# A change to a kernel

A Trainium2 kernel in Tile. Each change is traced through the code before it is run; then its result is given, and at the end why.

## The inputs

From the reference program:

~~~python
D_MODEL = 1024
BATCH = 1
SEQ = 1024
DEPTH = 1
HEAD_DIM = 64
N_Q_HEADS = 8
N_KV_HEADS = 2
GROUP = N_Q_HEADS // N_KV_HEADS
ATTN_WIDTH = N_Q_HEADS * HEAD_DIM
KV_WIDTH = N_KV_HEADS * HEAD_DIM
WINDOW = 128
BLOCK = 128
ROT_DIM = HEAD_DIM // 4
ROPE_THETA = 500000.0
CONV_WIDTH = D_MODEL - ATTN_WIDTH
CONV_K = 3
PROJ_WIDTH = ATTN_WIDTH + 2 * KV_WIDTH + 3 * CONV_WIDTH
MIX_WIDTH = ATTN_WIDTH + CONV_WIDTH
N_KEYS = 128
N_EXPERTS = N_KEYS * N_KEYS
PEER_HEADS = 8
PEER_QDIM = 256
PEER_HALF = PEER_QDIM // 2
PEER_TOPK = 16
PEER_CHUNK = 128
DN_ALPHA = (2.0 * DEPTH) ** 0.25
DN_BETA = (8.0 * DEPTH) ** -0.25
LN_EPS = 1e-5
kernel_name = "hymba_swa_sink_shortconv_peer_deepnorm"
_drawn_inputs = setup_inputs
def setup_inputs(seed: int = 0) -> dict:
    key = jax.random.key(seed)
    ks = jax.random.split(key, 20)
    f32 = jnp.float32
    nrm = lambda k, shape, scale: jax.random.normal(k, shape, f32) * scale
    x = jax.random.normal(ks[0], (BATCH, SEQ, D_MODEL), f32)
    offs = jax.random.randint(ks[1], (BATCH, 1), 0, 1024, dtype=jnp.int32)
    positions = (jnp.arange(SEQ, dtype=jnp.int32)[None, :] + offs).astype(jnp.int32)
    return {
        "x": x,
        "positions": positions,
        "w_in": nrm(ks[2], (DEPTH, D_MODEL, PROJ_WIDTH), D_MODEL ** -0.5),
        "b_in": nrm(ks[3], (DEPTH, PROJ_WIDTH), 0.02),
        "attn_sinks": nrm(ks[4], (DEPTH, N_Q_HEADS), 0.5),
        "conv_w": nrm(ks[5], (DEPTH, CONV_K, CONV_WIDTH), CONV_K ** -0.5),
        "w_out": nrm(ks[6], (DEPTH, MIX_WIDTH, D_MODEL), MIX_WIDTH ** -0.5 * DN_BETA),
        "b_out": nrm(ks[7], (DEPTH, D_MODEL), 0.02),
        "ln1_g": 1.0 + nrm(ks[8], (DEPTH, D_MODEL), 0.02),
        "ln1_b": nrm(ks[9], (DEPTH, D_MODEL), 0.02),
        "w_pq": nrm(ks[10], (DEPTH, D_MODEL, PEER_HEADS * PEER_QDIM), D_MODEL ** -0.5),
        "sub_keys1": nrm(ks[11], (DEPTH, N_KEYS, PEER_HALF), PEER_HALF ** -0.5),
        "sub_keys2": nrm(ks[12], (DEPTH, N_KEYS, PEER_HALF), PEER_HALF ** -0.5),
        "u_experts": nrm(ks[13], (DEPTH, N_EXPERTS, D_MODEL), D_MODEL ** -0.5),
        "v_experts": nrm(ks[14], (DEPTH, N_EXPERTS, D_MODEL), (PEER_HEADS * PEER_TOPK) ** -0.5 * DN_BETA),
        "ln2_g": 1.0 + nrm(ks[15], (DEPTH, D_MODEL), 0.02),
        "ln2_b": nrm(ks[16], (DEPTH, D_MODEL), 0.02),
    }
def setup_inputs(seed=0):
    import zlib
    import numpy as np
    out = dict(_drawn_inputs(seed))
    spreads = {}
    factors = {'b_in': 4.243,
     'attn_sinks': 8.0,
     'b_out': 3.563,
     'ln1_g': 2.957,
     'ln1_b': 2.812,
     'sub_keys1': 2.698,
     'sub_keys2': 2.703,
     'u_experts': 2.924,
     'ln2_g': 2.865,
     'ln2_b': 2.858}
    for name, (base, spread) in spreads.items():
        noise = np.random.default_rng([zlib.crc32(name.encode()), seed]).standard_normal(out[name].shape)
        drawn = base * np.exp(spread * noise) if base else spread * noise
        out[name] = __import__('jax').numpy.asarray(drawn.astype(out[name].dtype))
    for name, factor in factors.items():
        out[name] = (out[name] * factor).astype(out[name].dtype)
    return out
~~~

## The kernel

This version passes the check below.

~~~python
import math
from contextlib import ExitStack
import numpy as np
import concourse.bacc as bacc
import concourse.bass as bass
import concourse.tile as tile
from concourse import mybir
from concourse.bass_utils import run_bass_kernel_spmd
from concourse.masks import make_identity
from concourse._compat import with_exitstack
F32 = mybir.dt.float32
F32R = mybir.dt.float32r
F16 = mybir.dt.float16
BF16 = mybir.dt.bfloat16
I32 = mybir.dt.int32
U32 = mybir.dt.uint32
AF = mybir.ActivationFunctionType
ALU = mybir.AluOpType
AX = mybir.AxisListType
PS = bass.MemoryType.PSUM
DR = bass.MemoryType.DRAM
P = 128
T = 1024
D = 1024
NJ = D // P
NB = T // P
HD = 64
NQH = 8
NH = 8
TOPK = 16
ROT = 16
ALPHA = 2.0 ** 0.25
EPS = 1e-5
NEG = -1.0e30
LOW = -3.0e38
MAGIC = 12582912.0
INV_FREQ = [float(np.float32(500000.0 ** (-i / ROT))) for i in range(0, ROT, 2)]
GROUPS = [[0, 1], [2, 3], [4, 5], [6, 7]]
DENSE = [0, 1, 2, 3, 4]
ROWS = [5, 6, 7]
D0 = DENSE[0]
ND = len(DENSE)
TD = ND * P
HALVES = [256, TD - 256] if TD > 512 else [TD]
NMAX = max(len(g) for g in GROUPS) * P
NC = 128
QUAD = 4
TG = 32
OT = 8
HB = 64
GSCALE = 2.0 ** 15
NGATHER = 4
TK = 6
ORDER = (0, 1)
AHEAD = 8
NW = 5
WIDTH = [TOPK // (a + 1) for a in range(TOPK)]
START = [sum(WIDTH[:a]) for a in range(TOPK)]
NCAND = sum(WIDTH)
def _pieces(value, bits, count):
    out = []
    for i in range(count - 1):
        m, e = math.frexp(value)
        p = math.ldexp(math.floor(m * 2 ** bits), e - bits)
        out.append(p)
        value -= p
    out.append(float(np.float32(value)))
    return out
@with_exitstack
def block_kernel(ctx: ExitStack, tc: tile.TileContext, d, out):
    nc = tc.nc
    act = nc.scalar.activation
    V = nc.vector
    G = nc.gpsimd
    const = ctx.enter_context(tc.tile_pool(name="const", bufs=1))
    dram = ctx.enter_context(tc.tile_pool(name="dram", bufs=1, space=DR))
    keep = ctx.enter_context(tc.tile_pool(name="keep", bufs=1))
    h1d = dram.tile([NB, P, D], F32, name="h1d")
    hTd = dram.tile([2, P, NJ, TD], F32, name="hTd")
    gd = dram.tile([TD // TG, P, NC, TG], F32, name="gd")
    ident = const.tile([P, P], F32, name="ident")
    make_identity(nc, ident)
    idx, gw, e12 = {}, {}, {}
    def layer_norm(o, src, par, small, sums=None):
        s = small.tile([P, 8], F32, name="lnst", bufs=2)
        junk = small.tile([P, D], F16, name="junk")
        if sums is None:
            act(junk, src, AF.Copy, accum_out=s[:, 0:1])
        else:
            V.tensor_reduce(s[:, 0:1], sums, axis=AX.X, op=ALU.add)
        V.tensor_scalar(s[:, 1:2], s[:, 0:1], -1.0 / D, None, op0=ALU.mult)
        act(junk, src, AF.Square, bias=s[:, 1:2], accum_out=s[:, 2:3])
        V.tensor_scalar(s[:, 3:4], s[:, 2:3], 1.0 / D, EPS, op0=ALU.mult, op1=ALU.add)
        act(s[:, 4:5], s[:, 3:4], AF.Sqrt)
        V.reciprocal(s[:, 5:6], s[:, 4:5])
        V.tensor_tensor(s[:, 6:7], s[:, 5:6], s[:, 5:6], op=ALU.mult)
        V.tensor_tensor(s[:, 6:7], s[:, 6:7], s[:, 3:4], op=ALU.mult)
        V.tensor_scalar(s[:, 6:7], s[:, 6:7], -0.5, 1.5, op0=ALU.mult, op1=ALU.add)
        V.tensor_tensor(s[:, 5:6], s[:, 5:6], s[:, 6:7], op=ALU.mult)
        V.scalar_tensor_tensor(o, src, s[:, 1:2], par[0], op0=ALU.add, op1=ALU.mult)
        V.scalar_tensor_tensor(o, o, s[:, 5:6], par[1], op0=ALU.mult, op1=ALU.add)
    def split(dh, dl, src, eng=nc.vector):
        act(dh, src, AF.Copy)
        eng.tensor_tensor(dl, src, dh.bitcast(F32), op=ALU.subtract)
    ln2d = d["lnp"].rearrange("(o a) e -> o a e", o=1)
    tk = ctx.enter_context(tc.tile_pool(name="tk", bufs=1))
    with ExitStack() as s1:
        p1 = s1.enter_context(tc.tile_pool(name="p1", bufs=1))
        gb = s1.enter_context(tc.tile_pool(name="gb", bufs=1))
        p2 = s1.enter_context(tc.tile_pool(name="p2", bufs=1))
        pk = s1.enter_context(tc.tile_pool(name="pk", bufs=2, space=PS))
        pm = s1.enter_context(tc.tile_pool(name="pm", bufs=2, space=PS))
        pt = s1.enter_context(tc.tile_pool(name="pt", bufs=2, space=PS))
        bias = p1.tile([P, 26], F32, name="bias")
        nc.sync.dma_start(bias, d["bias"])
        def topk16(vals, inds, src, scr, n):
            V.max(vals[:, 0:8], src)
            V.max_index(inds[:, 0:8], vals[:, 0:8], src)
            V.match_replace(scr[:, :n], vals[:, 0:8], src, LOW)
            V.max(vals[:, 8:16], scr[:, :n])
            V.max_index(inds[:, 8:16], vals[:, 8:16], scr[:, :n])
        def tree(m, o):
            V.tensor_tensor(m[:, :, 0:8], m[:, :, 0:8], m[:, :, 8:16], op=ALU.add)
            V.tensor_tensor(m[:, :, 0:4], m[:, :, 0:4], m[:, :, 4:8], op=ALU.add)
            V.tensor_tensor(m[:, :, 0:2], m[:, :, 0:2], m[:, :, 2:4], op=ALU.add)
            V.tensor_tensor(o, m[:, :, 0], m[:, :, 1], op=ALU.add)
        def gates_of_all(tb, e1, e2, g):
            f3 = gb.tile([P, 3, P], F32, name="f3")
            ei = gb.tile([P, P], I32, name="ei")
            V.tensor_copy(f3[:, 0], e1.rearrange("p h k -> p (h k)"))
            V.tensor_copy(ei, e2.rearrange("p h k -> p (h k)"))
            V.tensor_scalar(ei, ei, 7, None, op0=ALU.bitwise_and)
            V.tensor_copy(f3[:, 2], ei)
            V.tensor_tensor(f3[:, 1], e2.rearrange("p h k -> p (h k)"), f3[:, 2], op=ALU.subtract)
            tp = pk.tile([P, 4, P], F32, name="pk")
            for i in range(3):
                nc.tensor.transpose(tp[:, i], f3[:, i], ident)
            nc.tensor.transpose(tp[:, 3], g.rearrange("p h k -> p (h k)"), ident)
            iT = gb.tile([P, 5, P], F16, name="iT", bufs=2)
            act(iT[:, 0:3], tp[:, 0:3], AF.Copy)
            act(iT[:, 3], tp[:, 3], AF.Copy, scale=GSCALE)
            V.scalar_tensor_tensor(iT[:, 4], tp[:, 3], GSCALE, iT[:, 3], op0=ALU.mult, op1=ALU.subtract)
            def wide(o, i, n, step, t0):
                wshp = [P, n, HB // OT, OT]
                V.tensor_tensor(o.rearrange("p n (a t) -> p n a t", t=OT),
                                iT[:, i, t0:t0 + HB].rearrange("p (a t) -> p a t", t=OT)[:, None].to_broadcast(wshp),
                                keys[:, 0:n * step:step, None, :].to_broadcast(wshp), op=ALU.is_equal)
            shp = [P, P, OT]
            for t0 in range(0, P, TG):
                if t0 % HB == 0:
                    da = gb.tile([P, 16, HB], F16, name="da")
                    wide(da, 1, 16, 8, t0)
                    db = gb.tile([P, 3, 8, HB], F16, name="db")
                    wide(db[:, 0], 2, 8, 1, t0)
                    for i in (1, 2):
                        V.tensor_tensor(db[:, i], db[:, 0], iT[:, 2 + i, None, t0:t0 + HB].to_broadcast([P, 8, HB]),
                                        op=ALU.mult)
                st = [gb.tile([P, NC // 2, TG], F32, name="st", bufs=3) for _ in range(2)]
                for t1 in range(t0, t0 + TG, OT):
                    ts = slice(t1, t1 + OT)
                    td = slice(t1 % HB, t1 % HB + OT)
                    def mk(name):
                        return tk.tile(shp, F16, name=name, tag="dec", bufs=4)
                    o1, oh, ol = mk("o1"), mk("oh"), mk("ol")
                    V.tensor_tensor(o1, iT[:, 0, None, ts].to_broadcast(shp), keys, op=ALU.is_equal)
                    for o, i in ((oh, 1), (ol, 2)):
                        V.tensor_tensor(o.rearrange("p (a b) t -> p a b t", b=8),
                                        da[:, :, None, td].to_broadcast([P, 16, 8, OT]),
                                        db[:, i, None, :, td].to_broadcast([P, 16, 8, OT]), op=ALU.mult)
                    for t2 in range(0, OT, 4):
                        ps = pk.tile([P, 4, P], F32, name="pk")
                        for t in range(4):
                            nc.tensor.matmul(ps[:, t], oh[:, :, t2 + t], o1[:, :, t2 + t], start=True, stop=False)
                            nc.tensor.matmul(ps[:, t], ol[:, :, t2 + t], o1[:, :, t2 + t], start=False, stop=True)
                        tt = t1 - t0 + t2
                        for z in range(2):
                            act(st[z][:, :, tt:tt + 4].rearrange("p n t -> p t n"),
                                ps[:, :, z * 64:(z + 1) * 64], AF.Copy, scale=1.0 / GSCALE)
                    yield
                for z in range(2):
                    nc.sync.dma_start(gd[((tb - D0) * P + t0) // TG, :, z * 64:(z + 1) * 64], st[z])
        def product_keys(tb, v16, i16):
            cand = tk.tile([P, NH, NCAND], F32, name="cand")
            for a in range(8):
                w = WIDTH[a]
                V.tensor_tensor(cand[:, :, START[a]:START[a] + w], v16[:, 1, :, 0:w],
                                v16[:, 0, :, a:a + 1].to_broadcast([P, NH, w]), op=ALU.add)
            V.tensor_tensor(cand[:, :, START[8]:], v16[:, 0, :, 8:16],
                            v16[:, 1, :, 0:1].to_broadcast([P, NH, 8]), op=ALU.add)
            sc = tk.tile([P, NH, TOPK], F32, name="sc")
            pi = tk.tile([P, NH, TOPK], U32, name="pi")
            scr = tk.tile([P, P], F32, name="scr2", bufs=2)
            for h in range(NH):
                topk16(sc[:, h], pi[:, h], cand[:, h], scr, NCAND)
                if h % 2:
                    yield
            g = (keep if tb in ROWS else tk).tile([P, NH, TOPK], F32, name=f"g{tb}" if tb in ROWS else "g")
            V.tensor_tensor(g, sc, sc[:, :, 0:1].to_broadcast([P, NH, TOPK]), op=ALU.subtract)
            act(g, g, AF.Exp)
            gs = tk.tile([P, NH], F32, name="gs")
            V.tensor_reduce(gs, g, axis=AX.X, op=ALU.add)
            V.reciprocal(gs, gs)
            V.tensor_tensor(g, g, gs[:, :, None].to_broadcast([P, NH, TOPK]), op=ALU.mult)
            pf = tk.tile([P, NH, TOPK], F16, name="pf")
            V.tensor_copy(pf, pi)
            fi = tk.tile([P, 2, NH, TOPK], F16, name="fi")
            V.tensor_copy(fi, i16)
            df = tk.tile([P, 2, NH, TOPK], F16, name="df")
            V.tensor_copy(df[:, :, :, 0:1], fi[:, :, :, 0:1])
            V.tensor_tensor(df[:, :, :, 1:], fi[:, :, :, 1:], fi[:, :, :, :-1], op=ALU.subtract)
            e1 = tk.tile([P, NH, TOPK], F16, name="e1")
            e2 = tk.tile([P, NH, TOPK], F16, name="e2")
            HH = NH // 2
            for q in range(2):
                hs = slice(q * HH, (q + 1) * HH)
                shp = [P, HH, TOPK, TOPK]
                def mk(name):
                    return tk.tile(shp, F16, name=name, tag="dec", bufs=4)
                x1, x2 = mk("x1"), mk("x2")
                act(x1, df[:, 0, hs, :, None].to_broadcast(shp), AF.Copy)
                act(x2, df[:, 1, hs, :, None].to_broadcast(shp), AF.Copy)
                ge = mk("ge")
                V.tensor_tensor(ge, pf[:, hs, None, :].to_broadcast(shp), thr[:, None].to_broadcast(shp), op=ALU.is_ge)
                V.tensor_tensor(x1, x1, ge, op=ALU.mult)
                tree(x1, e1[:, hs])
                yield
                V.tensor_tensor(ge, ge, dst[:, None].to_broadcast(shp), op=ALU.mult)
                b = tk.tile([P, HH, TOPK], F16, name="b")
                tree(ge, b)
                V.tensor_tensor(b, pf[:, hs], b, op=ALU.subtract)
                yield
                g2 = mk("g2")
                V.tensor_tensor(g2, b[:, :, None, :].to_broadcast(shp), rnk[:, None].to_broadcast(shp), op=ALU.is_ge)
                V.tensor_tensor(x2, x2, g2, op=ALU.mult)
                tree(x2, e2[:, hs])
                yield
            e12[tb] = (e1, e2)
            gw[tb] = g
            if tb in ROWS:
                ef = tk.tile([P, NH, TOPK], F32, name="ef")
                V.scalar_tensor_tensor(ef, e1, 128.0, e2, op0=ALU.mult, op1=ALU.add)
                ix = keep.tile([P, NH * TOPK], I32, name=f"ix{tb}")
                V.tensor_copy(ix, ef.rearrange("p h k -> p (h k)"))
                idx[tb] = ix
            else:
                yield from gates_of_all(tb, e1, e2, g)
        NM = NMAX
        kT = p1.tile([P, 2, P + NM], F32, name="kT")
        utail = p1.tile([P, 4, 2], F32, name="utail")
        V.memset(utail, 0.0)
        vprev = None
        best = {}
        side = iter(())
        loads = []
        def weights(c):
            raw = p2.tile([P, NJ, P], F32, name="raw", tag="raw", bufs=3)
            loads.append(nc.sync.dma_start(raw, d["wall"][c]))
            wh = p2.tile([P, NJ, P], F32R, name="wh", bufs=2)
            wl = p2.tile([P, NJ, P], F32R, name="wl", bufs=2)
            split(wh, wl, raw, G)
            return wh, wl
        def project(c, mov, n, w=None):
            wh, wl = w or weights(c)
            ps = pm.tile([P, 512], F32, name="mm")
            mh, ml = mov
            for j in range(NJ):
                for i, (w, m) in enumerate(((wh, mh), (wh, ml), (wl, mh))):
                    nc.tensor.matmul(ps[:, :n], w[:, j], m[:, j, :n], start=(j == 0 and i == 0),
                                     stop=(j == NJ - 1 and i == 2))
            next(side, None)
            if c % 3:
                for _ in range(1):
                    next(side, None)
            return ps
        def spans(gi):
            blocks = GROUPS[gi]
            return blocks, len(blocks), len(blocks) * P, blocks[0] * P
        def rows_in(gi):
            blocks, nb, n, t0 = spans(gi)
            first = weights(0)
            xh = p2.tile([P, NJ, NM], F32R, name="xh", tag="T", bufs=4)
            xl = p2.tile([P, NJ, NM], F32R, name="xl", tag="T", bufs=4)
            for j in range(0, NJ, 2):
                raw = p2.tile([P, 2, NM], F32, name="rawx", tag="raw", bufs=3)
                nc.sync.dma_start(raw[:, :, :n], d["xT"][:, j:j + 2, t0:t0 + n])
                split(xh[:, j:j + 2, :n], xl[:, j:j + 2, :n], raw[:, :, :n])
            qkv = p1.tile([P, nb, 768], F32, name="qkv", tag="qkv")
            for c in range(6):
                ps = project(c, (xh, xl), n, None if c else first)
                cT = p2.tile([P, NM], F32, name="cT", bufs=2)
                act(cT[:, :n], ps[:, :n], AF.Identity, bias=bias[:, c:c + 1])
                tp = pt.tile([P, 4, P], F32, name="tp")
                for b in range(nb):
                    nc.tensor.transpose(tp[:, b], cT[:, b * P:(b + 1) * P], ident)
                act(qkv[:, :, c * P:(c + 1) * P], tp[:, :nb], AF.Copy)
            return xh, xl, qkv
        def scores(gi, b, qkv):
            tb = GROUPS[gi][b]
            if b == 0 and gi:
                last = P * len(GROUPS[gi - 1])
                V.tensor_copy(kT[:, :, 0:P], kT[:, :, last:last + P])
            qk = qkv[:, b, 0:640].rearrange("p (h e) -> p h e", e=HD)
            ra = p1.tile([P, 10, ROT], F32, name="ra", bufs=2)
            rb = p1.tile([P, 10, ROT], F32, name="rb", bufs=2)
            V.tensor_tensor(ra, qk[:, :, 0:ROT], cs[:, tb:tb + 1].to_broadcast([P, 10, ROT]), op=ALU.mult)
            V.tensor_tensor(rb, qk[:, :, 0:ROT], sn[:, tb:tb + 1].to_broadcast([P, 10, ROT]), op=ALU.mult)
            V.tensor_tensor(qk[:, :, 0:8], ra[:, :, 0:8], rb[:, :, 8:16], op=ALU.subtract)
            V.tensor_tensor(qk[:, :, 8:16], ra[:, :, 8:16], rb[:, :, 0:8], op=ALU.add)
            kd = p1.tile([P, 2, 2, HD], F32, name="kd", bufs=2)
            V.tensor_copy(kd, qk[:, 8:10, None].to_broadcast([P, 2, 2, HD]))
            vn = p1.tile([P, P], F32, name="vn", bufs=3)
            V.tensor_copy(vn, qkv[:, b, 640:768])
            tp = pt.tile([P, 4, P], F32, name="tp")
            for c in range(4):
                nc.tensor.transpose(tp[:, c], qkv[:, b, c * P:(c + 1) * P], ident)
            qT = p1.tile([P, 4, P], F32, name="qT")
            act(qT, tp, AF.Copy, scale=HD ** -0.5)
            tp = pt.tile([P, 4, P], F32, name="tp")
            for c in range(2):
                nc.tensor.transpose(tp[:, c], kd[:, c].rearrange("p a e -> p (a e)"), ident)
            act(kT[:, :, (b + 1) * P:(b + 2) * P], tp[:, 0:2], AF.Copy)
            first = tb == 0
            k0 = P if first else 0
            nk = 2 * P - k0
            nm = p1.tile([P, NQH], F32, name="nm", bufs=2)
            den = p1.tile([P, NQH], F32, name="den", bufs=2)
            S = []
            for hp in range(2):
                s = p1.tile([P, 4, nk], F32, name="S", tag="t4k", bufs=TK)
                sp = [pm.tile([P, 2, 256], F32, name=f"sp{z}", tag="sp", bufs=2) for z in range(2)]
                for z in range(2):
                    nc.tensor.matmul(sp[z][:, :, :nk], identb, maskb[:, None, k0:].to_broadcast([P, 2, nk]),
                                     start=True, stop=False)
                for hh in range(2):
                    pr = 2 * hp + hh
                    for z in range(2):
                        zs = slice(z * HD, (z + 1) * HD)
                        nc.tensor.matmul(sp[z][:, hh, :nk], qT[zs, pr], kT[zs, pr // 2, b * P + k0:(b + 2) * P],
                                         start=False, stop=(hh == 1))
                h0 = 4 * hp
                for z in range(2):
                    V.tensor_reduce(nm[:, h0 + z:h0 + 4:2], sp[z][:, :, :nk], axis=AX.X, op=ALU.max, negate=True)
                V.tensor_tensor(nm[:, h0:h0 + 4], nm[:, h0:h0 + 4], nsinks[:, h0:h0 + 4], op=ALU.min)
                for z in range(2):
                    for hh in range(2):
                        h4 = 2 * hh + z
                        act(s[:, h4], sp[z][:, hh, :nk], AF.Exp, bias=nm[:, h0 + h4:h0 + h4 + 1],
                            accum_out=den[:, h0 + h4:h0 + h4 + 1])
                S.append(s)
            se = p1.tile([P, NQH], F32, name="se", bufs=2)
            V.tensor_tensor(se, sinks, nm, op=ALU.add)
            act(se, se, AF.Exp)
            V.tensor_tensor(den, den, se, op=ALU.add)
            V.reciprocal(den, den)
            return S, den, vn, k0, nk
        def values(b, y, S, den, vn, k0, nk):
            nonlocal vprev
            yh, yl = y
            po = pm.tile([P, NQH, HD], F32, name="po", tag="sp", bufs=2)
            for hp in range(2):
                pT = p1.tile([P, 4, nk], F32, name="pT", tag="t4k", bufs=TK)
                for hh in range(2):
                    tp = pt.tile([P, 2, nk], F32, name="tp")
                    for z in range(2):
                        for kk in range(0, nk, P):
                            nc.tensor.transpose(tp[:, z, kk:kk + P], S[hp][:, 2 * hh + z, kk:kk + P], ident)
                    act(pT[:, 2 * hh:2 * hh + 2], tp, AF.Copy)
                for h4 in range(4):
                    h = 4 * hp + h4
                    vs = slice((h // 4) * HD, (h // 4 + 1) * HD)
                    for kk in range(0, nk, P):
                        vt = vn if kk == nk - P else vprev
                        nc.tensor.matmul(po[:, h], pT[:, h4, kk:kk + P], vt[:, vs],
                                         start=(kk == 0), stop=(kk == nk - P))
            vprev = vn
            ya = p1.tile([P, NQH, HD], F32, name="ya")
            V.tensor_tensor(ya, po, den[:, :, None].to_broadcast([P, NQH, HD]), op=ALU.mult)
            tp = pt.tile([P, 4, P], F32, name="tp")
            for c in range(4):
                nc.tensor.transpose(tp[:, c], ya[:, 2 * c:2 * c + 2].rearrange("p a e -> p (a e)"), ident)
            split(yh[:, 0:4, b * P:(b + 1) * P], yl[:, 0:4, b * P:(b + 1) * P], tp)
        def conv(gi, c, x, y):
            blocks, nb, n, t0 = spans(gi)
            xh, xl = x
            yh, yl = y
            pc = project(10 + c, (xh, xl), n)
            gc = p2.tile([P, NM], F32, name="cT", bufs=2)
            act(gc[:, :n], pc[:, :n], AF.Identity, bias=bias[:, 10 + c:11 + c])
            px = project(14 + c, (xh, xl), n)
            u = p1.tile([P, NM + 2], F32, name="u")
            V.tensor_copy(u[:, 0:2], utail[:, c])
            V.scalar_tensor_tensor(u[:, 2:n + 2], px[:, :n], bias[:, 14 + c:15 + c], gc[:, :n],
                                   op0=ALU.add, op1=ALU.mult)
            V.tensor_copy(utail[:, c], u[:, n:n + 2])
            cv = p1.tile([P, NM], F32, name="cv")
            act(cv[:, :n], u[:, 0:n], AF.Copy, scale=convw[:, c, 0:1])
            for t in (1, 2):
                V.scalar_tensor_tensor(cv[:, :n], u[:, t:t + n], convw[:, c, t:t + 1], cv[:, :n],
                                       op0=ALU.mult, op1=ALU.add)
            pg = project(6 + c, (xh, xl), n)
            V.scalar_tensor_tensor(cv[:, :n], pg[:, :n], bias[:, 6 + c:7 + c], cv[:, :n],
                                   op0=ALU.add, op1=ALU.mult)
            split(yh[:, 4 + c, :n], yl[:, 4 + c, :n], cv[:, :n])
        def mixed(gi, y):
            blocks, nb, n, t0 = spans(gi)
            yh, yl = y
            r = p1.tile([P, nb, D], F32, name="r", tag="r")
            rsum = p1.tile([P, nb, 8], F32, name="rsum", bufs=2)
            with tc.issue_after(loads[-1].ins):
                nc.sync.dma_start(r, d["x"][t0:t0 + n].rearrange("(b p) e -> p b e", p=P))
            for c in range(8):
                ps = project(18 + c, (yh, yl), n)
                mT = p2.tile([P, NM], F32, name="cT", bufs=2)
                act(mT[:, :n], ps[:, :n], AF.Identity, bias=bias[:, 18 + c:19 + c])
                tp = pt.tile([P, 4, P], F32, name="tp")
                for b in range(nb):
                    nc.tensor.transpose(tp[:, b], mT[:, b * P:(b + 1) * P], ident)
                for b in range(nb):
                    rc = r[:, b, c * P:(c + 1) * P]
                    V.scalar_tensor_tensor(rc, rc, ALPHA, tp[:, b], op0=ALU.mult, op1=ALU.add,
                                           accum_out=rsum[:, b, c:c + 1])
            return r, rsum
        def normed(gi, r, rsum):
            blocks, nb, n, t0 = spans(gi)
            hh_ = p2.tile([P, NJ, NM], F32R, name="hh", tag="T", bufs=4)
            hl_ = p2.tile([P, NJ, NM], F32R, name="hl", tag="T", bufs=4)
            for b, tb in enumerate(blocks):
                layer_norm(r[:, b], r[:, b], (ln1[:, 0], ln1[:, 1]), p1, rsum[:, b])
                nc.sync.dma_start(h1d[tb], r[:, b])
                for q in range(2):
                    tp = pt.tile([P, 4, P], F32, name="tp")
                    for j in range(4):
                        nc.tensor.transpose(tp[:, j], r[:, b, (4 * q + j) * P:(4 * q + j + 1) * P], ident)
                    split(hh_[:, 4 * q:4 * q + 4, b * P:(b + 1) * P], hl_[:, 4 * q:4 * q + 4, b * P:(b + 1) * P], tp)
            lo, hi = [f(t for t in blocks if t in DENSE) if any(t in DENSE for t in blocks) else None
                      for f in (min, max)]
            if lo is not None:
                dsl = slice((lo - D0) * P, (hi + 1 - D0) * P)
                ssl = slice((lo - blocks[0]) * P, (hi + 1 - blocks[0]) * P)
                nc.sync.dma_start(hTd[0, :, :, dsl], hh_[:, :, ssl].bitcast(F32))
                nc.sync.dma_start(hTd[1, :, :, dsl], hl_[:, :, ssl].bitcast(F32))
            return hh_, hl_
        def keys_of(gi, h):
            blocks, nb, n, t0 = spans(gi)
            hh_, hl_ = h
            v16 = [tk.tile([P, 2, NH, TOPK], F32, name="v16", bufs=4) for b in range(nb)]
            i16 = [tk.tile([P, 2, NH, TOPK], U32, name="i16", bufs=4) for b in range(nb)]
            for c in range(16):
                ps = project(26 + c, (hh_, hl_), n)
                qq = p2.tile([P, NM], F32, name="cT", bufs=2)
                act(qq[:, :n], ps[:, :n], AF.Copy)
                sp = pt.tile([P, 4, P], F32, name="tp")
                for b in range(nb):
                    nc.tensor.matmul(sp[:, b], qq[:, b * P:(b + 1) * P], skT[:, c % 2], start=True, stop=True)
                for b in range(nb):
                    scr = tk.tile([P, P], F32, name="scr", bufs=2)
                    topk16(v16[b][:, c % 2, c // 2], i16[b][:, c % 2, c // 2], sp[:, b], scr, P)
            for b, tb in enumerate(blocks):
                best[tb] = (v16[b], i16[b])
        def chosen(gi):
            for tb in sorted(GROUPS[gi], key=lambda t: t in ROWS):
                yield from product_keys(tb, *best[tb])
        xin = rows_in(0)
        skT = const.tile([P, 2, P], F32, name="skT")
        nc.sync.dma_start(skT, d["skT"].rearrange("s p n -> p s n"))
        mask = p1.tile([P, 2 * P], F32, name="mask")
        G.memset(mask, 0.0)
        G.affine_select(out=mask, in_=mask, pattern=[[1, 2 * P]], compare_op=ALU.is_gt, fill=NEG,
                        base=0, channel_multiplier=-1)
        G.affine_select(out=mask, in_=mask, pattern=[[-1, 2 * P]], compare_op=ALU.is_ge, fill=NEG,
                        base=P, channel_multiplier=1)
        maskb = p1.tile([P, 2 * P], BF16, name="maskb")
        G.tensor_copy(maskb, mask)
        identb = p1.tile([P, P], BF16, name="identb")
        G.tensor_copy(identb, ident)
        convw = p1.tile([P, 4, 3], F32, name="convw")
        nc.sync.dma_start(convw, d["convw"])
        sinks = p1.tile([P, NQH], F32, name="sinks")
        nc.sync.dma_start(sinks, d["sinks"].to_broadcast([P, NQH]))
        nsinks = p1.tile([P, NQH], F32, name="nsinks")
        V.tensor_scalar(nsinks, sinks, -1.0, None, op0=ALU.mult)
        ln1 = p1.tile([P, 2, D], F32, name="ln1")
        nc.gpsimd.dma_start(ln1, d["lnp"].rearrange("(o a) e -> o a e", o=1)[:, 0:2].to_broadcast([P, 2, D]))
        thr = tk.tile([P, TOPK, TOPK], F16, name="thr")
        dst = tk.tile([P, TOPK, TOPK], F16, name="dst")
        rnk = tk.tile([P, TOPK, TOPK], F16, name="rnk")
        for r in range(TOPK):
            G.memset(thr[:, r], float(START[r]) if r else -1.0)
            G.memset(dst[:, r], float(START[r] - START[r - 1]) if r else 0.0)
            G.memset(rnk[:, r], float(r) if r else -1.0)
        keys = gb.tile([P, P, OT], F16, name="keys")
        G.iota(keys, pattern=[[1, P], [0, OT]], base=0, channel_multiplier=0,
               allow_small_or_imprecise_dtypes=True)
        cs = p1.tile([P, NB, ROT], F32, name="cs")
        sn = p1.tile([P, NB, ROT], F32, name="sn")
        posi = p1.tile([P, NB], I32, name="posi")
        nc.sync.dma_start(posi, d["pos"])
        posf = p1.tile([P, NB], F32, name="posf")
        V.tensor_copy(posf, posi)
        ang = p1.tile([P, NB, 8], F32, name="ang")
        for i, f in enumerate(INV_FREQ):
            V.tensor_scalar(ang[:, :, i], posf, f, None, op0=ALU.mult)
        n = p1.tile([P, NB, 8], F32, name="n")
        for scale, bits, count in ((4096.0, 7, 4), (1.0, 11, 3)):
            full = 2.0 * math.pi * scale
            V.tensor_scalar(n, ang, float(np.float32(1.0 / full)), MAGIC, op0=ALU.mult, op1=ALU.add)
            V.tensor_scalar(n, n, MAGIC, None, op0=ALU.subtract)
            for c in _pieces(full, bits, count):
                V.scalar_tensor_tensor(ang, n, -c, ang, op0=ALU.mult, op1=ALU.add)
        lim = float(np.nextafter(np.float32(math.pi), np.float32(0)))
        V.tensor_scalar(ang, ang, lim, -lim, op0=ALU.min, op1=ALU.max)
        act(sn[:, :, 0:8], ang, AF.Sin)
        V.tensor_scalar(n, ang, float(np.float32(math.pi / 2)), float(np.float32(2 * math.pi)),
                        op0=ALU.is_gt, op1=ALU.mult)
        V.tensor_scalar(ang, ang, float(np.float32(math.pi / 2)), None, op0=ALU.add)
        V.tensor_tensor(ang, ang, n, op=ALU.subtract)
        V.tensor_scalar(ang, ang, lim, -lim, op0=ALU.min, op1=ALU.max)
        act(cs[:, :, 0:8], ang, AF.Sin)
        V.tensor_copy(sn[:, :, 8:16], sn[:, :, 0:8])
        V.tensor_copy(cs[:, :, 8:16], cs[:, :, 0:8])
        for gi, blocks in enumerate(GROUPS):
            xh, xl, qkv = xin
            y = [p2.tile([P, NJ, NM], F32R, name=f"y{z}", tag="T", bufs=4) for z in range(2)]
            a = [scores(gi, 0, qkv)]
            for c in range(4):
                conv(gi, c, (xh, xl), y)
                if c + 1 < len(blocks):
                    a.append(scores(gi, c + 1, qkv))
                if c and c <= len(blocks):
                    values(c - 1, y, *a[c - 1])
            r, rsum = mixed(gi, y)
            if gi + 1 < len(GROUPS):
                xin = rows_in(gi + 1)
            h = normed(gi, r, rsum)
            keys_of(gi, h)
            for _ in side:
                pass
            side = chosen(gi)
    with ExitStack() as s2:
        gp = s2.enter_context(tc.tile_pool(name="gp", bufs=1, reuse_waits="tile"))
        pd = s2.enter_context(tc.tile_pool(name="pd", bufs=6, space=PS, reuse_waits="tile"))
        pg = s2.enter_context(tc.tile_pool(name="pg", bufs=1, space=PS, reuse_waits="tile"))
        dh = s2.enter_context(tc.tile_pool(name="dh", bufs=1, reuse_waits="tile"))
        dn = s2.enter_context(tc.tile_pool(name="dn", bufs=1, reuse_waits="tile"))
        lens = HALVES
        offs = [sum(lens[:i]) for i in range(len(lens))]
        hT = [dh.tile([P, NJ, TD], F32R, name=f"hT{z}") for z in range(2)]
        for j in range(NJ):
            for z in range(2):
                with tc.issue_after(loads[j - NJ].ins), tc.high_priority():
                    nc.sync.dma_start(hT[z][:, j].bitcast(F32), hTd[z, :, j])
        accT = None
        def second_norm(tb, src):
            par = []
            for i in (2, 3):
                p = gp.tile([P, D], F32, name="ln2", tag="t4k", bufs=NGATHER)
                G.dma_start(p, ln2d[:, i:i + 1].to_broadcast([P, 1, D]).rearrange("p a e -> p (a e)"))
                par.append(p)
            o = gp.tile([P, D], F32, name="o", tag="t4k", bufs=NGATHER)
            layer_norm(o, src, par, gp)
            G.dma_start(out[tb * P:(tb + 1) * P], o)
        W = {}
        gq = {}
        def up(c):
            q = c // QUAD
            raw = dn.tile([P, NJ, P], F32, name="uraw", tag="raw", bufs=4)
            nc.sync.dma_start(raw, d["uT"][c])
            uh = dn.tile([P, NJ, P], F32R, name="uh", tag="uh", bufs=2)
            ul = dn.tile([P, NJ, P], F32R, name="ul", tag="ul", bufs=2)
            split(uh, ul, raw)
            ps = [pd.tile([P, 512], F32, name="pd") for _ in lens]
            for j in range(NJ):
                for k, (w, z) in enumerate(((uh, 0), (uh, 1), (ul, 0))):
                    for i, n in enumerate(lens):
                        nc.tensor.matmul(ps[i][:, :n], w[:, j], hT[z][:, j, offs[i]:offs[i] + n], start=(j == 0 and k == 0),
                                         stop=(j == NJ - 1 and k == 2))
            if q not in gq:
                gq[q] = dn.tile([P, TD // TG, QUAD, TG], F32, name="gq", bufs=2)
                nc.sync.dma_start(gq[q], gd[:, :, q * QUAD:(q + 1) * QUAD].rearrange("a p c t -> p a c t"))
            ge = dn.tile([P, TD], F32, name="ge", bufs=2)
            for i, n in enumerate(lens):
                act(ge[:, offs[i]:offs[i] + n], ps[i][:, :n], AF.Gelu)
            V.tensor_tensor(ge.rearrange("p (a t) -> p a t", t=TG), ge.rearrange("p (a t) -> p a t", t=TG),
                            gq[q][:, :, c % QUAD], op=ALU.mult)
            wh = dn.tile([P, TD], F32R, name="Wh", bufs=NW)
            wl = dn.tile([P, TD], F32R, name="Wl", bufs=NW)
            split(wh, wl, ge)
            W[c] = (wh, wl)
        def values_of(q, jj, tags=("vh", "vl")):
            raw = dn.tile([P, 2, QUAD, P], F32, name="vraw", tag="raw", bufs=4)
            nc.sync.dma_start(raw, d["vL"][q, jj])
            vh = dn.tile([P, 2, QUAD, P], F32R, name="vh", tag=tags[0], bufs=2)
            vl = dn.tile([P, 2, QUAD, P], F32R, name="vl", tag=tags[1], bufs=2)
            split(vh, vl, raw, G if jj < 2 else V)
            return vh, vl
        def add(q, j, v, halves):
            nonlocal accT
            if accT is None:
                accT = dn.tile([P, NJ, TD], F32, name="accT")
            vh, vl = v
            ps = {i: pd.tile([P, 512], F32, name="pd") for i in halves}
            for k in range(QUAD):
                wh, wl = W[q * QUAD + k]
                for p, (vv, w) in enumerate(((vh, wh), (vh, wl), (vl, wh))):
                    for i in halves:
                        n = lens[i]
                        nc.tensor.matmul(ps[i][:, :n], vv[:, j % 2, k], w[:, offs[i]:offs[i] + n],
                                         start=(k == 0 and p == 0), stop=(k == QUAD - 1 and p == 2))
            for i in halves:
                n = lens[i]
                o = accT[:, j, offs[i]:offs[i] + n]
                if q == 0:
                    act(o, ps[i][:, :n], AF.Copy)
                else:
                    V.tensor_tensor(o, o, ps[i][:, :n], op=ALU.add)
        def down(q, jj):
            v = values_of(q, jj)
            for j in (2 * jj, 2 * jj + 1):
                add(q, j, v, range(len(lens)))
        def finish(b):
            h1 = dn.tile([P, D], F32, name="h1f", tag="raw", bufs=4)
            nc.sync.dma_start(h1, h1d[DENSE[b]])
            sums = gp.tile([P, 2], F32, name="sums", bufs=2)
            for z in range(2):
                tp = pd.tile([P, 4, P], F32, name="pd")
                for j in range(4):
                    nc.tensor.transpose(tp[:, j], accT[:, 4 * z + j, b * P:(b + 1) * P], ident)
                hz = h1[:, z * 512:(z + 1) * 512]
                V.scalar_tensor_tensor(hz, hz, ALPHA, tp.rearrange("p a e -> p (a e)"), op0=ALU.mult, op1=ALU.add,
                                       accum_out=sums[:, z:z + 1])
            layer_norm(h1, h1, par, gp, sums)
            nc.sync.dma_start(out[DENSE[b] * P:(DENSE[b] + 1) * P], h1)
        def gathered(tb):
            g = gw[tb].rearrange("p h k -> p (h k)")
            h1 = gp.tile([P, D], F32, name="h1", tag="t4k", bufs=NGATHER)
            G.dma_start(h1, h1d[tb])
            h1p = pg.tile([P, D], F32, name="pg")
            act(h1p, h1, AF.Copy)
            a = gp.tile([P, P], F32, name="a", bufs=2)
            for k in range(P):
                row = gp.tile([P, D], F32, name="row", tag="t4k", bufs=NGATHER)
                G.indirect_dma_start(out=row, out_offset=None, in_=d["u"],
                                     in_offset=bass.IndirectOffsetOnAxis(ap=idx[tb][:, k:k + 1], axis=0))
                V.scalar_tensor_tensor(row, row, 1.0, h1p, op0=ALU.mult, op1=ALU.mult, accum_out=a[:, k:k + 1])
                yield
            act(a, a, AF.Gelu)
            V.tensor_tensor(a, a, g, op=ALU.mult)
            acc = pg.tile([P, D], F32, name="pg")
            h1 = gp.tile([P, D], F32, name="h1", tag="t4k", bufs=NGATHER)
            G.dma_start(h1, h1d[tb])
            act(acc, h1, AF.Copy, scale=ALPHA)
            for k in range(P):
                row = gp.tile([P, D], F32, name="row", tag="t4k", bufs=NGATHER)
                G.indirect_dma_start(out=row, out_offset=None, in_=d["v"],
                                     in_offset=bass.IndirectOffsetOnAxis(ap=idx[tb][:, k:k + 1], axis=0))
                V.scalar_tensor_tensor(acc, row, a[:, k:k + 1], acc, op0=ALU.mult, op1=ALU.add)
                yield
            second_norm(tb, acc)
        def all_gathered():
            for tb in ROWS:
                yield from gathered(tb)
        steps = all_gathered()
        total = 2 * P * len(ROWS)
        units = NC + NC // QUAD * 4
        done = 0
        def advance(u):
            nonlocal done
            while done < min(total, AHEAD + (total - AHEAD) * u * 10 // (9 * units)):
                next(steps, None)
                done += 1
        unit = 0
        last = NC // QUAD - 1
        for q in range(last + 1):
            seq = [(up, q * QUAD)]
            if q:
                seq += [(down, q - 1, jj) for jj in range(4)]
            seq += [(up, q * QUAD + i) for i in range(1, QUAD)]
            for f, *args in seq:
                f(*args)
                next(side, None)
                unit += 1
                advance(unit)
        vs = [values_of(last, jj, ("vh", "vl") if jj < 2 else ("uh", "ul")) for jj in range(4)]
        for _ in steps:
            pass
        par = []
        for i in (2, 3):
            p = gp.tile([P, D], F32, name="ln2", tag="t4k", bufs=NGATHER)
            nc.sync.dma_start(p, ln2d[:, i:i + 1].to_broadcast([P, 1, D]).rearrange("p a e -> p (a e)"))
            par.append(p)
        for i in ORDER:
            for j in range(NJ):
                add(last, j, vs[j // 2], [i])
            for b in range(offs[i] // P, (offs[i] + lens[i]) // P):
                finish(b)
def lay_out(i):
    def m(name):
        return np.asarray(i[name])
    f = np.ascontiguousarray
    x = m("x")[0]
    w = np.concatenate([m("w_in")[0], m("w_out")[0], m("w_pq")[0]], axis=1)
    nch = w.shape[1] // P
    return {
        "x": f(x),
        "xT": f(x.T.reshape(NJ, P, T).transpose(1, 0, 2)),
        "pos": f(m("positions")[0].reshape(NB, P).T),
        "wall": f(w.reshape(NJ, P, nch, P).transpose(2, 1, 0, 3)),
        "bias": f(np.concatenate([m("b_in")[0], m("b_out")[0]]).reshape(26, P).T),
        "sinks": f(m("attn_sinks")),
        "convw": f(m("conv_w")[0].reshape(3, 4, P).transpose(2, 1, 0)),
        "lnp": f(np.stack([m("ln1_g")[0], m("ln1_b")[0], m("ln2_g")[0], m("ln2_b")[0]])),
        "skT": f(np.stack([m("sub_keys1")[0].T, m("sub_keys2")[0].T])),
        "u": f(m("u_experts")[0]),
        "v": f(m("v_experts")[0]),
        "uT": f(m("u_experts")[0].reshape(NC, P, NJ, P).transpose(0, 3, 2, 1)),
        "vL": f(m("v_experts")[0].reshape(NC // QUAD, QUAD, P, NJ // 2, 2, P).transpose(0, 3, 2, 4, 1, 5)),
    }
def kernel(**inputs):
    nc = bacc.Bacc("TRN2", target_bir_lowering=False, num_devices=1)
    arrays = {f"in_{k}": a for k, a in lay_out(inputs).items()}
    d = {k[3:]: nc.dram_tensor(k, a.shape, mybir.dt.from_np(a.dtype), kind="ExternalInput").ap()
         for k, a in arrays.items()}
    out = nc.dram_tensor("out_0_dram", (T, D), F32, kind="ExternalOutput").ap()
    with tile.TileContext(nc, schedule_with_timeline_sim=True) as tc:
        block_kernel(tc, d, out)
    r = run_bass_kernel_spmd(nc, [arrays], core_ids=[0])
    return r.results[0]["out_0_dram"].reshape(1, T, D)
~~~

## The check

Each version is built for the chip and then run in the instruction-level simulator with its race detector on. The run must end, and the outputs must be finite and agree with the reference within bounds. A version can fail by a data race, a semaphore race, a deadlock, NaN or inf, wrong values, a read of memory that it has not written, or a refusal by the build. The simulator fills memory that was never written with NaN and refuses most reads of bytes that still belong to an earlier tile. Tile gives a tile its slot at its first write; tiles of one tag take their slots in the order in which the code first writes them, while other ready work may be reordered; a deadlock over slots is found when the kernel is built.

## Change 1, to the kernel above

~~~diff
--- before.py
+++ after.py
@@ -35,7 +35,7 @@
 LOW = -3.0e38
 MAGIC = 12582912.0
 INV_FREQ = [float(np.float32(500000.0 ** (-i / ROT))) for i in range(0, ROT, 2)]
-GROUPS = [[0, 1], [2, 3], [4, 5], [6, 7]]
+GROUPS = [[0, 1], [2, 3, 4], [5, 6, 7]]
 DENSE = [0, 1, 2, 3, 4]
 ROWS = [5, 6, 7]
 D0 = DENSE[0]
@@ -50,7 +50,7 @@
 HB = 64
 GSCALE = 2.0 ** 15
 NGATHER = 4
-TK = 6
+TK = 5
 ORDER = (0, 1)
 AHEAD = 8
 NW = 5
@@ -155,7 +155,7 @@
                     for i in (1, 2):
                         V.tensor_tensor(db[:, i], db[:, 0], iT[:, 2 + i, None, t0:t0 + HB].to_broadcast([P, 8, HB]),
                                         op=ALU.mult)
-                st = [gb.tile([P, NC // 2, TG], F32, name="st", bufs=3) for _ in range(2)]
+                st = [gb.tile([P, NC // 4, TG], F32, name="st", bufs=4) for _ in range(4)]
                 for t1 in range(t0, t0 + TG, OT):
                     ts = slice(t1, t1 + OT)
                     td = slice(t1 % HB, t1 % HB + OT)
@@ -173,12 +173,12 @@
                             nc.tensor.matmul(ps[:, t], oh[:, :, t2 + t], o1[:, :, t2 + t], start=True, stop=False)
                             nc.tensor.matmul(ps[:, t], ol[:, :, t2 + t], o1[:, :, t2 + t], start=False, stop=True)
                         tt = t1 - t0 + t2
-                        for z in range(2):
+                        for z in range(4):
                             act(st[z][:, :, tt:tt + 4].rearrange("p n t -> p t n"),
-                                ps[:, :, z * 64:(z + 1) * 64], AF.Copy, scale=1.0 / GSCALE)
+                                ps[:, :, z * 32:(z + 1) * 32], AF.Copy, scale=1.0 / GSCALE)
                     yield
-                for z in range(2):
-                    nc.sync.dma_start(gd[((tb - D0) * P + t0) // TG, :, z * 64:(z + 1) * 64], st[z])
+                for z in range(4):
+                    nc.sync.dma_start(gd[((tb - D0) * P + t0) // TG, :, z * 32:(z + 1) * 32], st[z])
         def product_keys(tb, v16, i16):
             cand = tk.tile([P, NH, NCAND], F32, name="cand")
             for a in range(8):
@@ -269,7 +269,7 @@
                                      stop=(j == NJ - 1 and i == 2))
             next(side, None)
             if c % 3:
-                for _ in range(1):
+                for _ in range(2):
                     next(side, None)
             return ps
         def spans(gi):
@@ -308,7 +308,7 @@
             V.tensor_tensor(qk[:, :, 8:16], ra[:, :, 8:16], rb[:, :, 0:8], op=ALU.add)
             kd = p1.tile([P, 2, 2, HD], F32, name="kd", bufs=2)
             V.tensor_copy(kd, qk[:, 8:10, None].to_broadcast([P, 2, 2, HD]))
-            vn = p1.tile([P, P], F32, name="vn", bufs=3)
+            vn = p1.tile([P, P], F32, name="vn", bufs=4)
             V.tensor_copy(vn, qkv[:, b, 640:768])
             tp = pt.tile([P, 4, P], F32, name="tp")
             for c in range(4):
@@ -322,8 +322,8 @@
             first = tb == 0
             k0 = P if first else 0
             nk = 2 * P - k0
-            nm = p1.tile([P, NQH], F32, name="nm", bufs=2)
-            den = p1.tile([P, NQH], F32, name="den", bufs=2)
+            nm = p1.tile([P, NQH], F32, name="nm", bufs=3)
+            den = p1.tile([P, NQH], F32, name="den", bufs=3)
             S = []
             for hp in range(2):
                 s = p1.tile([P, 4, nk], F32, name="S", tag="t4k", bufs=TK)
@@ -463,7 +463,7 @@
         xin = rows_in(0)
         skT = const.tile([P, 2, P], F32, name="skT")
         nc.sync.dma_start(skT, d["skT"].rearrange("s p n -> p s n"))
-        mask = p1.tile([P, 2 * P], F32, name="mask")
+        mask = p1.tile([P, 2 * P], F32, name="mask", tag="t4k", bufs=TK)
         G.memset(mask, 0.0)
         G.affine_select(out=mask, in_=mask, pattern=[[1, 2 * P]], compare_op=ALU.is_gt, fill=NEG,
                         base=0, channel_multiplier=-1)
@@ -524,17 +524,17 @@
             a = [scores(gi, 0, qkv)]
             for c in range(4):
                 conv(gi, c, (xh, xl), y)
+                if c and c <= len(blocks):
+                    values(c - 1, y, *a[c - 1])
                 if c + 1 < len(blocks):
                     a.append(scores(gi, c + 1, qkv))
-                if c and c <= len(blocks):
-                    values(c - 1, y, *a[c - 1])
             r, rsum = mixed(gi, y)
             if gi + 1 < len(GROUPS):
                 xin = rows_in(gi + 1)
             h = normed(gi, r, rsum)
-            keys_of(gi, h)
             for _ in side:
                 pass
+            keys_of(gi, h)
             side = chosen(gi)
     with ExitStack() as s2:
         gp = s2.enter_context(tc.tile_pool(name="gp", bufs=1, reuse_waits="tile"))
@@ -658,6 +658,8 @@
             second_norm(tb, acc)
         def all_gathered():
             for tb in ROWS:
+                while tb not in gw:
+                    next(side)
                 yield from gathered(tb)
         steps = all_gathered()
         total = 2 * P * len(ROWS)
~~~

### Trace

1. Hunks in order.
 - `GROUPS` becomes 2, 3 and 3 blocks, so `NMAX` is 384. This touches kT, the "T" tiles, `qkv`, `r`, `cT`, `u`, `cv` and `rsum`.
 - `TK` goes from 6 to 5 (tag "t4k").
 - `st` goes from two 8 KiB tiles (bufs 3) to four 4 KiB tiles (bufs 4), with matching copies and stores to `gd`.
 - `project` gives two extra `next(side, None)` calls.
 - `vn` has 4 bufs; `nm` and `den` have 3.
 - `mask` joins "t4k".
 - `values` is emitted before the next `scores`.
 - `side` is drained before `keys_of`.
 - `all_gathered` pulls `side` until `tb` is in `gw`.

2. Shapes at n = 384. `project` writes `ps[:, :n]`, 1536 bytes of a 2 KiB bank, and its operands `w[:, j]` and `m[:, j, :384]` are full. The `[P, 4, P]` transposes of `cT` and `mT` use `tp[:, 0:3]`. `rawx` is `[P, 2, 384]`, 3 KiB in a 4 KiB slot. `sp[:, b]` for b = 0..2 stays in one bank. PSUM stays at pk 2, pt 2, mm 2 and sp 2, or eight banks. Nothing outgrows the one-bank limit that the Trainium skill gives in its PSUM page.

3. kT is `[P, 2, 512]`. Group 0 writes columns 128:256 and 256:384. Group 1 at b = 0 has last = 256 and copies 256:384 to 0:128, which is block 1. It then writes 128:256, 256:384 and 384:512. Group 2 copies 384:512, which is block 4. Block 2 of a group reads `2P:4P` = 256:512, all written. The source and destination of each copy are disjoint.

4. Loop order. With three blocks, c=0 gives scores(1), c=1 gives values(0) then scores(2), c=2 gives values(1), and c=3 gives values(2), since 3 <= 3. With two blocks, values(0) runs at c=1 and values(1) at c=2. `vprev` advances block by block across groups. Every column block of `y[:, 0:4]` is written before `mixed`.

5. Do five t4k slots close a cycle? `mask` takes one slot and frees it after the G copy to `maskb`. The S pairs of blocks 0 and 1 hold four. In values(0), pT for hp 0 takes the fifth, and pT for hp 1 can take the slot of S0[0] once its transposes are done. Block 2's S pair comes after values(0), so four are again live, and values(1) has a fifth. The old order, scores(2) before values(0), would have held six; the moved line closes this.

6. `vn` peaks at three (vprev, vn0, vn1), and after values(0) at vn0, vn1, vn2. Four slots suffice. `den` and `nm` have at most two or three live, against three slots.

7. Tag "T": xh, xl and y hold four. The next xh, xl are written after the last conv has read the old pair. hh, hl are written after `mixed` has read y. The next y waits for `keys_of`, which needs neither the new y nor a fifth slot. `qkv` and `r` have one slot each: the last `scores` precedes the next `rows_in`, and `normed` stores `r` before the next `mixed` loads it.

8. `v16` and `i16` have four slots. With `keys_of` before the drain, group 1 tiles that chosen(1) had not yet read would be live beside group 2's three. Now chosen(gi-1) is fully emitted first, so its reads release the old tiles, and three new ones fit. `project` inside `keys_of` meets an exhausted generator and its default `None` absorbs that.

9. `st`: four tiles are live, four slots. `z*32:(z+1)*32` for z = 0..3 covers 0:128 of both `ps` and `gd`. The eight 4-column copies fill tt 0..28, so every byte stored was written. Tiles of the next t0 wait only for these four stores, which wait for no later tile.

10. `hTd`: group 0 writes 0:256. Group 1 has lo 2 and hi 4, so dsl is 256:640 and ssl is 0:384. Group 2 has no dense block and gives None. All 640 columns are written before hT reads them. `loads` entries still exist for `j - NJ`; an hT load's memory releases are dependencies of its scheduling, so it is not placed ahead of the weight loads that they need.

11. Space in stage 1, bytes per partition, tiles padded to 32.
 - const 1536, keep 3072.
 - tk: thr/dst/rnk 1536, dec 8192, cand 1600, v16 and i16 8192, scr and scr2 2048, the rest 4000; total 25568.
 - p1: t4k 20480, r 12288, qkv 9216, ln1 8192, kT 4096, ra/rb 2560, kd, vn, qT, ya and junk 2048 each, u 1568, cv 1536, cs/sn 1024, maskb 512, ang/n 512, identb 256, small ones 864; total 73344.
 - gb: st 16384, db 3072, iT 2560, da 2048, keys 2048, f3 1536, ei 512; total 28160.
 - p2: T 49152, wh/wl 16384, raw 12288, cT 3072; total 80896.
 
 The sum is 212576. The Trainium skill's SBUF page gives about 208 KiB usable. It fits with a few hundred bytes left, a thin margin if the builder keeps further constants.

12. Stage 2: all three ROWS blocks now go through chosen(2) there. They use only tk, keep and const tiles, because `gates_of_all` (pk and gb, closed) is the dense branch. Unit 1 calls `next(side, None)`, then advance(1) asks for 8 + 7600//2304 = 11 steps. `gathered(5)` needs gw[5] and idx[5]; the loop pulls `side` until gw[5] exists. Between `gw[tb] = g` and `idx[tb] = ix` there is no yield, so idx is set too.

13. Can the bare `next(side)` raise StopIteration inside the generator? That needs block 7 missing when reached. A block yields 4 + 6 = 10 times, so about 30 in all, one per unit. gathered(6) begins past step 256, near unit 76; by then 6 and 7 are in `gw`. The loop does not run for them.

14. Nothing found fails. The riskiest points are the space total, closed by the sum in step 11, and v16/i16 reuse, closed by the drain before `keys_of`. The forecast is a pass, with the remaining doubt on the build's space limit.

Verdict before the run: it passes the check (chance of passing: 84 in 100).

### Result

The version passed the check.

## Why change 1 passed

A near version deadlocked:

~~~text
DeadlockException: Deadlock detected!
Tile tp_3162 (needed by I-3163, InstMatmult from kernel.py::366) is waiting for a slot of tag 'tp' (without tag= or offset=, a tile's tag is its name) of pool 'pt' (bufs=2); all of that tag's slots are held by tp_3141, tp_3147.
Tile pT_3140 (needed by I-3146, InstActivation from kernel.py::367) is waiting for a slot of tag 't4k' of pool 'p1' (bufs=5); all of that tag's slots are held by S_2513, S_2757, S_2773, S_3102, S_3118.
Tile wh_4097 (needed by I-4099, InstActivation from kernel.py::103) is waiting for a slot of tag 'wh' (without tag= or offset=, a tile's tag is its name) of pool 'p2' (bufs=2); all of that tag's slots are held by wh_3963, wh_4013.
[cut]
~~~

From that version to this one:

~~~diff
--- before.py
+++ after.py
@@ -525,8 +525,8 @@
             for c in range(4):
                 conv(gi, c, (xh, xl), y)
+                if c and c <= len(blocks):
+                    values(c - 1, y, *a[c - 1])
                 if c + 1 < len(blocks):
                     a.append(scores(gi, c + 1, qkv))
-                if c and c <= len(blocks):
-                    values(c - 1, y, *a[c - 1])
             r, rsum = mixed(gi, y)
             if gi + 1 < len(GROUPS):
~~~

The easiest place to break is tag "t4k" in a group of three blocks. It has five slots, shared by `s` in `scores` and `pT` in `values`, and each block's `scores` takes two `s` tiles. This version emits `values(c - 1, y, *a[c - 1])` before `a.append(scores(gi, c + 1, qkv))`. At c=1 only the S pairs of blocks 0 and 1 are live, so the first `pT` gets the fifth slot. The second `pT` can reuse the slot of `S[0]` of block 0. Block 2's pair comes only after these.

The near version emits scores(2) first, and six S tiles come before any `pT` in a tag of five. The message lists five holders: S_2513, then the pairs S_2757/S_2773 and S_3102/S_3118. Likely these are block 0's second tile and both tiles of blocks 1 and 2. Block 0's first tile was likely transposed into tp_3141 and tp_3147, and its slot went to S_3118. pT_3140 then has no slot, the two "tp" tiles cannot be evacuated, and tp_3162, which the next transposes need, waits for them.

The rule comes from the message and the stated Tile behaviour: slots go in code order at first write, so a `pT` behind a third S pair cannot overtake it. The passing original had six slots and groups of two blocks, hence at most four S tiles.

The trace in hindsight. Step 5 decided it: it counted four live S tiles plus a fifth slot for `pT`, and said that the old order "would have held six", which is the cycle the near version's message shows. The byte sum of step 11 was recounted: 1536 + 3072 + 25568 + 73344 + 28160 + 80896 = 212576, which leaves a few hundred bytes of about 208 KiB. The result settles the open doubt on the build's space limit. Step 10 rested partly on an assumption about how the scheduler places the hT loads behind the weight loads; the build and the run accepted that order in the simulator. A run on a chip is not run.

To carry over. When a group grows by one block and a tag shared by producer and consumer tiles is tight, count the tiles first written before the consumer that frees them. Do this in code order, including the slot the consumer itself needs.
